# A change to a kernel

A Trainium2 kernel in Tile. Each change is traced through the code before it is run; then its result is given, and at the end why.

## The inputs

From the reference program:

~~~python
D_MODEL = 1024
BATCH = 1
SEQ = 1024
DEPTH = 2
DEC_BATCH = 1
DEC_SEQ = 32
PAST_LEN = 512
CHUNK = 64
N_A_LAYERS = DEPTH // 2
N_B_LAYERS = DEPTH - N_A_LAYERS
D_RNN = 1408
N_RG_BLOCKS = 16
RG_BLOCK = D_RNN // N_RG_BLOCKS
CONV_W = 4
LRU_C = 8.0
N_HEADS = 16
N_KV_HEADS = 4
HEAD_DIM = 64
GROUP = N_HEADS // N_KV_HEADS
WINDOW = 128
WINDOW_CHUNKS = WINDOW // CHUNK
ROPE_THETA = 10000.0
EPS = 1e-6
kernel_name = "yoco_rglru_swa_sink_stream_step"
_drawn_inputs = setup_inputs
def setup_inputs(seed: int = 0) -> dict:
    key = jax.random.key(seed)
    ks = jax.random.split(key, 32)
    f32 = jnp.float32
    nrm = lambda k, shape, s: jax.random.normal(k, shape, f32) * s
    u = jax.random.uniform(ks[20], (N_A_LAYERS, D_RNN), f32, 0.9, 0.999)
    a0 = u ** (1.0 / LRU_C)
    lru_lambda = jnp.log(a0) - jnp.log1p(-a0)
    return {
        "x_prompt": nrm(ks[0], (BATCH, SEQ, D_MODEL), 1.0),
        "x_sample": nrm(ks[1], (DEC_BATCH, DEC_SEQ, D_MODEL), 1.0),
        "state_conv": nrm(ks[2], (N_A_LAYERS, DEC_BATCH, CONV_W - 1, D_RNN), 1.0),
        "state_rnn": nrm(ks[3], (N_A_LAYERS, DEC_BATCH, D_RNN), 0.5),
        "cache_k": nrm(ks[4], (DEC_BATCH, WINDOW, N_KV_HEADS, HEAD_DIM), 1.0),
        "cache_v": nrm(ks[5], (DEC_BATCH, WINDOW, N_KV_HEADS, HEAD_DIM), 1.0),
        "norm_pre_a": 1.0 + nrm(ks[6], (N_A_LAYERS, D_MODEL), 0.02),
        "w_in_a": nrm(ks[7], (N_A_LAYERS, D_MODEL, 2 * D_RNN), D_MODEL ** -0.5),
        "conv_w_a": nrm(ks[8], (N_A_LAYERS, CONV_W, D_RNN), CONV_W ** -0.5),
        "conv_b_a": nrm(ks[9], (N_A_LAYERS, D_RNN), 0.01),
        "w_gate_r": nrm(ks[10], (N_A_LAYERS, N_RG_BLOCKS, RG_BLOCK, RG_BLOCK), RG_BLOCK ** -0.5),
        "b_gate_r": nrm(ks[11], (N_A_LAYERS, D_RNN), 0.01),
        "w_gate_i": nrm(ks[12], (N_A_LAYERS, N_RG_BLOCKS, RG_BLOCK, RG_BLOCK), RG_BLOCK ** -0.5),
        "b_gate_i": nrm(ks[13], (N_A_LAYERS, D_RNN), 0.01),
        "lru_lambda": lru_lambda,
        "w_out_a": nrm(ks[14], (N_A_LAYERS, D_RNN, D_MODEL), D_RNN ** -0.5),
        "norm_post_a": 1.0 + nrm(ks[15], (N_A_LAYERS, D_MODEL), 0.02),
        "norm_kv": 1.0 + nrm(ks[16], (D_MODEL,), 0.02),
        "w_kv": nrm(ks[17], (D_MODEL, 2 * N_KV_HEADS * HEAD_DIM), D_MODEL ** -0.5),
        "norm_pre_b": 1.0 + nrm(ks[18], (N_B_LAYERS, D_MODEL), 0.02),
        "w_in_b": nrm(ks[19], (N_B_LAYERS, D_MODEL, 2 * N_HEADS * HEAD_DIM), D_MODEL ** -0.5),
        "attn_sinks": nrm(ks[21], (N_B_LAYERS, N_HEADS), 0.5),
        "w_out_b": nrm(ks[22], (N_B_LAYERS, N_HEADS * HEAD_DIM, D_MODEL), (N_HEADS * HEAD_DIM) ** -0.5),
        "norm_post_b": 1.0 + nrm(ks[23], (N_B_LAYERS, D_MODEL), 0.02),
    }
def setup_inputs(seed=0):
    import zlib
    import numpy as np
    out = dict(_drawn_inputs(seed))
    spreads = {}
    factors = {'b_gate_r': 8.0,
     'b_gate_i': 8.0,
     'norm_post_a': 3.101,
     'norm_kv': 2.819,
     'norm_pre_b': 3.649,
     'attn_sinks': 64.0,
     'norm_post_b': 17.281}
    for name, (base, spread) in spreads.items():
        noise = np.random.default_rng([zlib.crc32(name.encode()), seed]).standard_normal(out[name].shape)
        drawn = base * np.exp(spread * noise) if base else spread * noise
        out[name] = __import__('jax').numpy.asarray(drawn.astype(out[name].dtype))
    for name, factor in factors.items():
        out[name] = (out[name] * factor).astype(out[name].dtype)
    return out
~~~

## The kernel

This version passes the check below. Parts that the changes do not touch are left out, as marked.

~~~python
from contextlib import ExitStack
import numpy as np
import concourse.bass as bass
import concourse.tile as tile
from concourse import mybir
from concourse.masks import make_identity
F32 = mybir.dt.float32
F32R = mybir.dt.float32r
AF = mybir.ActivationFunctionType
ALU = mybir.AluOpType
AX = mybir.AxisListType
PSUM = bass.MemoryType.PSUM
DRAM = bass.MemoryType.DRAM
P = 128
SEQ, DEC = 1024, 32
TOK = SEQ + DEC
GAP = 3
S0 = SEQ + GAP
W = 1060
EPS = 1e-6
NEG = -1e30
KD = 8
MR = 11
NSA = [(0, 384), (384, 768), (768, W)]
NSB = [(0, 384), (384, 768), (768, TOK)]
OUT = [[(0, 384)], [(384, 768), (SEQ, TOK)], [(768, SEQ)]]
YC = [(0, 384), (384, 800)]
NP_A = 12
BLK = 88
def _neighbours(t):
    left, right = (P * t) % BLK, -(P * (t + 1)) % BLK
    out = []
    if t and left:
        out.append((t - 1, P - left, left))
    if t < MR - 1 and right:
        out.append((t + 1, 0, right))
    return out
PACKED, NATIVE = [], []
for _t in range(MR):
    _n = _neighbours(_t)
    _small = _n if sum(n for _, _, n in _n) <= 64 else [min(_n, key=lambda e: e[2])]
    PACKED.append(_small)
    NATIVE.append(next((s for s, _, _ in _n if s not in [e[0] for e in _small]), None))
DUAL = [t for t in range(MR) if NATIVE[t] is not None and PACKED[t][0][2] <= 60]
def _dual(t):
    (s, r0, n), = PACKED[t]
    (f, f0, m), = [e for e in _neighbours(t) if e[0] != s]
    k = P - m
    return [[(f, f0, m, 1), (s, r0, k, 0)], [(s, r0 + k, n - k, 0), (s, r0, n, 1), (s, r0, n, 0)]]
def width(parts):
    return sum(c1 - c0 for c0, c1 in parts)
def trunk(tc, A):
    with ExitStack() as ctx:
        _trunk(ctx, tc, tc.nc, A)
def _trunk(ctx, tc, nc, A):
    V, S, G = nc.vector, nc.scalar, nc.gpsimd
    def pool(name, side="left", bufs=1, **kw):
        return ctx.enter_context(tc.tile_pool(name=name, bufs=bufs, side=side, **kw))
    cst = pool("cst")
    dram = ctx.enter_context(tc.tile_pool(name="dram", bufs=1, space=DRAM))
    psctx = ExitStack()
    psum = psctx.enter_context(tc.tile_pool(name="psum", bufs=8, space=PSUM))
    ring = pool("ring")
    def urgent(offset=300):
        return tc.high_priority(offset=offset)
    def pin(i, on=True):
        return tc.keep_in_program_order(i) if on else i
    def bank(name, tag="mm", bufs=None):
        return psum.tile([P, 512], F32, tag=tag, name=name, bufs=bufs or nbank)
    nbank = 8
    GAIN_ACT = ('qA0', 'qB0', 'kA', 'kB')
    HI_DVE = ('ina13', 'ina14')
    LO_POOL = ('ina3', 'ina4', 'ina5', 'gate0', 'gate1')
    ones = cst.tile([P, P], F32, name="ones")
    V.memset(ones, 1.0 / 1024.0)
    epst = cst.tile([P, 1], F32, name="epst")
    V.memset(epst, EPS)
    wps = bank("warmup")
    for i in range(9):
        nc.tensor.matmul(wps[:, :P], ones, ones, start=True, stop=True)
    warm = cst.tile([P, 1], F32, name="warm")
    S.activation(warm, epst, AF.Tanh)
    gains = cst.tile([P, 5 * KD], F32, name="gains")
    nc.scalar.dma_start(gains, A["gains"])
    pa = cst.tile([P, MR, NP_A], F32, name="pa")
    convst = cst.tile([P, MR, 2, 3], F32, name="convst")
    rnnst = cst.tile([P, MR, 2], F32, name="rnnst")
    hscr = dram.tile([MR, P, W], F32, name="hscr")
    def g_of(which, k):
        return gains[:, which * KD + k:which * KD + k + 1]
    def split(dst_hi, dst_lo, src, lo_eng=None, hi_dve=False, behind=False):
        if hi_dve:
            V.tensor_copy(dst_hi, src)
        else:
            pin(S.activation(dst_hi, src, AF.Copy), behind)
        (lo_eng or V).tensor_tensor(dst_lo, src, dst_hi.bitcast(F32), op=ALU.subtract)
    def split_scaled(dst_hi, dst_lo, src, gain, behind=False):
        pin(S.activation(dst_hi, src, AF.Copy, scale=gain), behind)
        V.scalar_tensor_tensor(dst_lo, src, gain, dst_hi.bitcast(F32), op0=ALU.mult, op1=ALU.subtract)
    def weights(src, kn, name, gain=None):
        out = []
        for k0 in range(0, kn, 4):
            kk = min(4, kn - k0)
            if name == "kA":
                raw = late.tile([P, 4, P], F32, tag="raw", bufs=2, name=f"raw_{name}_{k0}")
            else:
                raw = ring.tile([P, 4, P], F32, tag="raw", bufs=4, name=f"raw_{name}_{k0}")
            nc.sync.dma_start(raw[:, :kk, :], src[:, k0:k0 + kk, :])
            if gain is not None and name not in GAIN_ACT:
                with urgent():
                    pin(G.tensor_tensor(raw[:, :kk, :], raw[:, :kk, :],
                                        gains[:, gain * KD + k0:gain * KD + k0 + kk].unsqueeze(2).to_broadcast([P, kk, P]),
                                        op=ALU.mult), name in ("qA1", "qB1"))
            hi = ring.tile([P, 4, P], F32R, tag="whi", bufs=6, name=f"whi_{name}_{k0}")
            lo = ring.tile([P, 4, P], F32R, tag="wlo", bufs=6, name=f"wlo_{name}_{k0}")
            with urgent():
                if name in GAIN_ACT:
                    for i in range(kk):
                        split_scaled(hi[:, i, :], lo[:, i, :], raw[:, i, :], g_of(gain, k0 + i))
                else:
                    split(hi[:, :kk, :], lo[:, :kk, :], raw[:, :kk, :], G if name in LO_POOL else None, name in HI_DVE)
            out += [(hi[:, i, :], lo[:, i, :]) for i in range(kk)]
        return out
    def mm3(ps, ws, xs, last=True, mid=None, behind=False):
        n = len(ws)
        for i, ((wh, wl), (xh, xl)) in enumerate(zip(ws, xs)):
            if mid and i == n // 2:
                mid()
            pin(nc.tensor.matmul(ps, wh, xh, start=i == 0, stop=False), behind and i == 0 or mid and i == n // 2)
            nc.tensor.matmul(ps, wh, xl, start=False, stop=False)
            nc.tensor.matmul(ps, wl, xh, start=False, stop=last and i == n - 1)
    def rsqrt_of(dst, sq, tmp_pool, nm, n):
        ps = bank(f"ss_{nm}")
        for i, x in enumerate(sq):
            pin(nc.tensor.matmul(ps[:, :n], ones, x, start=i == 0, stop=i == len(sq) - 1))
        y = tmp_pool(f"y_{nm}")
        t = tmp_pool(f"t_{nm}")
        S.activation(y, ps[:, :n], AF.Abs_reciprocal_sqrt, bias=epst, scale=1.0)
        V.scalar_tensor_tensor(t, ps[:, :n], EPS, y, op0=ALU.add, op1=ALU.mult)
        V.scalar_tensor_tensor(t, t, -0.5, y, op0=ALU.mult, op1=ALU.mult)
        V.scalar_tensor_tensor(dst, t, 1.5, y, op0=ALU.add, op1=ALU.mult)
    xctx = ExitStack()
    xpool = xctx.enter_context(tc.tile_pool(name="xpool", bufs=1, side="left"))
    rs = xpool.tile([P, W], F32, name="rs")
    xhi = [xpool.tile([P, W], F32R, name=f"xhi{k}") for k in range(KD)]
    xlo = [xpool.tile([P, W], F32R, name=f"xlo{k}") for k in range(KD)]
    bctx = ExitStack()
    rows = bctx.enter_context(tc.tile_pool(name="rows", bufs=1, side="right"))
    NROW, NS = 24, 3
    def row(name, dt=F32, w=W + 3):
        return rows.tile([P, W + 3], dt, tag="row", bufs=NROW, name=name)[:, :w]
    wts = {}
    def prep_in(m):
        wts[m] = weights(A["w_in_a"][m], KD, f"ina{m}")
    def x_of(c0, c1):
        return [(xhi[k][:, c0:c1], xlo[k][:, c0:c1]) for k in range(KD)]
    conv, chl, ext, gw, pack = {}, {}, {}, {}, {}
    def branch_mm(t, ns=(0, 1, 2), mid=None, behind=False):
        if t not in ext:
            ext[t] = row(f"ext{t}")
            G.memset(ext[t][:, 0:3], 0.0)
        banks = []
        for n in ns:
            c0, c1 = NSA[n]
            ps = bank(f"br{t}_{n}")
            mm3(ps[:, :c1 - c0], wts[t], x_of(c0, c1), mid=mid, behind=behind)
            banks.append((n, ps))
        return banks
    def branch_evac(t, banks):
        for n, ps in banks:
            c0, c1 = NSA[n]
            with urgent():
                V.tensor_tensor(ext[t][:, 3 + c0:3 + c1], ps[:, :c1 - c0], rs[:, c0:c1], op=ALU.mult)
    def branch_conv(t, n=None):
        c0, c1 = (0, W) if n is None else NSA[n]
        e = ext[t]
        if c0 == 0:
            conv[t] = row(f"conv{t}", w=W)
            chl[t] = (row(f"chi{t}", F32R, W), row(f"clo{t}", F32R, W))
        if c1 == W:
            G.tensor_copy(convst[:, t, 0, :], e[:, SEQ:SEQ + 3])
            G.tensor_copy(convst[:, t, 1, :], e[:, S0 + DEC:S0 + DEC + 3])
            G.tensor_copy(e[:, S0:S0 + 3], pa[:, t, 9:12])
            del ext[t]
        c = conv[t][:, c0:c1]
        pin(S.activation(c, e[:, c0:c1], AF.Identity, bias=pa[:, t, 4:5], scale=pa[:, t, 0:1]), n == 0)
        for k in (1, 2, 3):
            V.scalar_tensor_tensor(c, e[:, c0 + k:c1 + k], pa[:, t, k:k + 1], c, op0=ALU.mult, op1=ALU.add)
        if n is not None:
            split(*(x[:, c0:c1] for x in chl[t]), c)
    ident = cst.tile([P, P], F32, name="ident")
    make_identity(nc, ident)
    stat = cst.tile([P, 4, 9], F32, name="stat")
    G.memset(stat[:, 0, 8:9], 1.0)
    for c0, c1 in ((SEQ, S0), (S0 + DEC, W)):
        G.memset(rs[:, c0:c1], 0.0)
    wraw = [ring.tile([P, 4, P], F32, tag="raw", bufs=4, name=f"raw_ina0_{k0}") for k0 in (0, 4)]
    def x_load(n, k):
        c0, c1 = NSA[n]
        st = row(f"xst{n}_{k}", w=2 * (c1 - c0)).rearrange("p (k c) -> p k c", k=2)
        nc.sync.dma_start(st, A["xT"][k:k + 2].rearrange("k p c -> p k c")[:, :, c0:c1])
        return st
    def w_split(key, raws):
        wts[key] = []
        for i, raw in enumerate(raws):
            hi = ring.tile([P, 4, P], F32R, tag="whi", bufs=6, name=f"whi_{key}_{i}")
            lo = ring.tile([P, 4, P], F32R, tag="wlo", bufs=6, name=f"wlo_{key}_{i}")
            split(hi, lo, raw)
            wts[key] += [(hi[:, j, :], lo[:, j, :]) for j in range(4)]
    nc.scalar.dma_start(pa, A["pa"])
    nc.sync.dma_start(wraw[0], A["w_in_a"][0][:, 0:4, :])
    stages = {(0, 0): x_load(0, 0)}
    nc.sync.dma_start(wraw[1], A["w_in_a"][0][:, 4:8, :])
    for k in (2, 4, 6):
        stages[0, k] = x_load(0, k)
    w_split(0, wraw)
    def x_split(n, behind=False):
        c0, c1 = NSA[n]
        for k in range(KD):
            raw = stages[n, k - k % 2][:, k % 2, :]
            split_scaled(xhi[k][:, c0:c1], xlo[k][:, c0:c1], raw, g_of(0, k), behind and k == 0)
    def x_rows(n):
        out = []
        for t in range(3 * n, 3 * n + 3):
            xr = row(f"xr{t}", w=1024)
            nc.sync.dma_start(xr[:P if t < 8 else DEC], A["xr"][t * P:min(t * P + P, TOK)])
            out.append(xr)
        return out
    diag = row("diag", w=W)
    def x_stat(n, rows_):
        s, y, m, r = (stat[:, i, 3 * n:3 * n + 3] for i in range(4))
        with urgent():
            for t, xr in zip(range(3 * n, 3 * n + 3), rows_):
                k = P if t < 8 else DEC
                pin(S.activation(xr[:k], xr[:k], AF.Square, accum_out=stat[:k, 0, t:t + 1]), t in (0, 3))
            S.activation(y, s, AF.Abs_reciprocal_sqrt, bias=epst, scale=1.0 / 1024.0)
            V.tensor_scalar(m, s, 1.0 / 1024.0, EPS, op0=ALU.mult, op1=ALU.add)
            V.tensor_tensor(m, m, y, op=ALU.mult)
            V.scalar_tensor_tensor(m, m, -0.5, y, op0=ALU.mult, op1=ALU.mult)
            V.scalar_tensor_tensor(r, m, 1.5, y, op0=ALU.add, op1=ALU.mult)
            for i, t in enumerate(range(3 * n, 3 * n + 3)):
                k = P if t < 8 else DEC
                V.tensor_scalar(diag[:k, t * P:t * P + k], ident[:k, :k], stat[:k, 3, t:t + 1], None, op0=ALU.mult)
    def x_norm(n):
        ps = bank(f"rs{n}")
        for i, t in enumerate(range(3 * n, 3 * n + 3)):
            m = P if t < 8 else DEC
            pin(nc.tensor.matmul(ps[:, i * P:i * P + m], ones[:m], diag[:m, t * P:t * P + m], start=True, stop=True))
        with urgent():
            if n < 2:
                S.activation(rs[:, NSA[n][0]:NSA[n][1]], ps[:, :384], AF.Copy, scale=1024.0)
            else:
                S.activation(rs[:, 768:SEQ], ps[:, :256], AF.Copy, scale=1024.0)
                S.activation(rs[:, S0:S0 + DEC], ps[:, 256:256 + DEC], AF.Copy, scale=1024.0)
        for m in range(NS):
            branch_evac(m, open_[n][m])
        for m in range(NS):
            branch_conv(m, n)
    open_ = {0: [], 1: [], 2: []}
    def first_mm(n, m, mid=None, behind=False):
        if n == 0 and m:
            prep_in(m)
        open_[n].append(branch_mm(m, (n,), mid, behind))
    x_split(0)
    for m in range(NS):
        first_mm(0, m)
    for k in range(0, KD, 2):
        stages[1, k] = x_load(1, k)
    xr = [x_rows(0)]
    for k in range(0, KD, 2):
        stages[2, k] = x_load(2, k)
    xr += [x_rows(1), x_rows(2)]
    x_split(1)
    x_stat(0, xr[0])
    x_split(2, True)
    x_stat(1, xr[1])
    for n in (1, 2):
        for m in range(NS):
            first_mm(n, m, (lambda: x_norm(n - 1)) if m == 2 - n else None, m == 3 - n)
        if n == 1:
            x_stat(2, xr[2])
    prep_in(NS)
    first = branch_mm(NS, (0,), lambda: x_norm(2))
    sp = rows.tile([P, 6, MR], F32, name="sp")
    lam = pa[:, :, 7]
    e1, e2, e3, e4 = (sp[:, i, :] for i in range(4))
    nsp, psp = sp[:, 4, :], sp[:, 5, :]
    hb = rows.tile([P, 2, MR], F32, name="hb")
    S.activation(e1, lam, AF.Relu, scale=-1.0)
    S.activation(e2, lam, AF.Abs)
    S.activation(e2, e2, AF.Exp, scale=-1.0)
    G.tensor_scalar(e3, e2, 2.0, None, op0=ALU.add)
    V.reciprocal(e3, e3)
    G.tensor_tensor(e2, e2, e3, op=ALU.mult)
    G.tensor_tensor(e3, e2, e2, op=ALU.mult)
    G.tensor_scalar(e4, e3, 1.0 / 17.0, 1.0 / 15.0, op0=ALU.mult, op1=ALU.add)
    for d in (13.0, 11.0, 9.0, 7.0, 5.0, 3.0, 1.0):
        G.tensor_tensor(e4, e4, e3, op=ALU.mult)
        G.tensor_scalar(e4, e4, 1.0 / d, None, op0=ALU.add)
    G.tensor_tensor(e4, e4, e2, op=ALU.mult)
    G.tensor_scalar(e4, e4, 2.0, None, op0=ALU.mult)
    G.tensor_tensor(e4, e1, e4, op=ALU.add)
    G.tensor_scalar(nsp, e4, -4.0, None, op0=ALU.mult)
    G.tensor_scalar(psp, e4, 4.0, None, op0=ALU.mult)
    G.tensor_scalar(hb[:, 0, :], pa[:, :, 5], 0.5, None, op0=ALU.mult)
    G.tensor_scalar(hb[:, 1, :], pa[:, :, 6], 0.5, None, op0=ALU.mult)
    def prep_gate(t):
        w = gw[t] = weights(A["wg"][t], 4 + 2 * (NATIVE[t] is not None) + 2 * (t in DUAL), f"gate{t}")
        if t in DUAL:
            n = PACKED[t][0][2]
            for g in range(2):
                wh, wl = w[6 + g]
                with urgent():
                    V.tensor_copy(wh[64:64 + n], wl[64:64 + n])
    def pack_rows(t):
        if t in DUAL:
            pack[t] = []
            for i, pieces in enumerate(_dual(t)):
# ... lines 319 to 332 left out
    def gates(t):
# ... lines 334 to 336 left out
        for g in range(2):
            r = row(f"g{g}_{t}", w=W)
            ri.append(r)
            ws, src = [w[g]], [t]
            if NATIVE[t] is not None and t not in DUAL:
                ws.append(w[4 + g])
                src.append(NATIVE[t])
            for n, (c0, c1) in enumerate(NSA):
                ps = bank(f"gt{t}_{g}_{n}")[:, :c1 - c0]
                mm3(ps, ws, [(chl[s][0][:, c0:c1], chl[s][1][:, c0:c1]) for s in src], last=False)
                if t in DUAL:
                    for x in w[4 + g]:
                        nc.tensor.matmul(ps, x, chl[NATIVE[t]][0][:, c0:c1], start=False, stop=False)
                    for i, (pk, kp) in enumerate(packed):
                        nc.tensor.matmul(ps, w[2 + 4 * i + g][0][:kp], pk[:kp, c0:c1], start=False, stop=i == 1)
                else:
                    pk, kp = packed
                    nc.tensor.matmul(ps, w[2 + g][0][:kp], pk[:kp, c0:c1], start=False, stop=False)
                    nc.tensor.matmul(ps, w[2 + g][1][:kp], pk[:kp, c0:c1], start=False, stop=True)
                with urgent():
                    S.activation(r[:, c0:c1], ps, AF.Tanh, bias=hb[:, g, t:t + 1], scale=0.5)
        return ri
# ... lines 359 to 369 left out
        V.scalar_tensor_tensor(u, u, 1.0, r, op0=ALU.add, op1=ALU.mult)
        c = conv.pop(t)
        V.scalar_tensor_tensor(i, i, 1.0, c, op0=ALU.add, op1=ALU.mult)
        half[t] = (a, i, u)
    def recur_2(t):
        a, i, u = half.pop(t)
        pin(S.activation(u, u, AF.Sqrt), t == 8)
        if t < 7:
            S.activation(warm, u[:, 0:1], AF.Tanh)
        V.scalar_tensor_tensor(i, i, 0.5, u, op0=ALU.mult, op1=ALU.mult)
        G.tensor_copy(i[:, S0 - 1:S0], pa[:, t, 8:9])
        h = u
        V.tensor_tensor_scan(h, a, i, 0.0, ALU.mult, ALU.add)
        G.tensor_copy(rnnst[:, t, 0:1], h[:, SEQ - 1:SEQ])
        G.tensor_copy(rnnst[:, t, 1:2], h[:, S0 + DEC - 1:S0 + DEC])
        nc.sync.dma_start(hscr[t], h)
    half = {}
    SQ_POOL = (7, 8, 9, 10)
    def recur(t, ri):
        recur_1(t, ri)
        for x in (t,) if t < 8 else (8, 9, 10) if t == 10 else ():
            recur_2(x)
    gq = {}
    def gate_mm(m):
        gq[m] = []
        for n, (c0, c1) in enumerate(NSA):
            ps = bank(f"gb{m}_{n}")
            mm3(ps[:, :c1 - c0], wts[MR + m], x_of(c0, c1))
            gq[m].append(ps)
        del wts[MR + m]
    GATES_AT = ((), (), (), (0,), (1,), (2,), (3,), (4,), (5,), (6,), (7,), (8, 9, 10))
    for t in range(MR):
# ... lines 402 to 408 left out
        if t == 3:
            branch_evac(4, branch_mm(4, (0, 1)))
        with urgent():
            if t >= NS:
                branch_conv(t)
            if t >= 1:
                prep_gate(t - 1)
        ri = [gates(i) for i in GATES_AT[t]]
        with urgent():
            if t >= NS:
                split(*chl[t], conv[t], behind=True)
            if t >= 1:
                pack_rows(t - 1)
# ... lines 422 to 432 left out
    units = ctx.enter_context(tc.tile_pool(name="units", bufs=1, side="right", reuse_waits="tile"))
    NU, NV, NN = 44, 18, 3
    def unit(name, dt=F32, w=384):
        return units.tile([P, 416], dt, tag="u", bufs=NU, name=name)[:, :w]
    def norm_tile(name, w):
        return units.tile([P, 416], F32, tag="n", bufs=NN, name=name)[:, :w]
    def part(name, w):
        if w > 288:
            return unit(name, F32R, w)
        return units.tile([P, 288], F32R, tag="v", bufs=NV, name=name)[:, :w]
    yraw, yhl, hs = {}, {}, {}
    LATE = (9, 10)
    def load_h(m):
        for n, (c0, c1) in enumerate(NSA):
            hs[m, n] = unit(f"h{m}_{n}", w=c1 - c0)
            (nc.sync if m else nc.gpsimd).dma_start(hs[m, n], hscr[m][:, c0:c1])
    gut = {}
    def gate_evac(m, ns=(0, 1, 2)):
        for n in ns:
            c0, c1 = NSA[n]
            w = c1 - c0
            gut[m, n] = u, t = unit(f"u{m}_{n}", w=w), unit(f"t{m}_{n}", w=w)
            with urgent():
                V.tensor_tensor(u, gq[m][n][:, :w], rs[:, c0:c1], op=ALU.mult)
            S.activation(t, u, AF.Tanh, scale=0.5)
    def gate_post(m):
        for n in range(3):
# ... lines 460 to 464 left out
            V.scalar_tensor_tensor(t, t, 1.0, u, op0=ALU.add, op1=ALU.mult)
            y = unit(f"y{m}_{n}", w=wb) if m in LATE else u[:, :wb]
            if n < 2:
                V.scalar_tensor_tensor(y, t, 0.5, h, op0=ALU.mult, op1=ALU.mult)
            else:
                V.scalar_tensor_tensor(y[:, :256], t[:, :256], 0.5, h[:, :256], op0=ALU.mult, op1=ALU.mult)
                V.scalar_tensor_tensor(y[:, 256:], t[:, 256 + GAP:256 + GAP + DEC], 0.5,
                                       h[:, 256 + GAP:256 + GAP + DEC], op0=ALU.mult, op1=ALU.mult)
            if m in LATE:
                yraw[m, n] = y
            else:
                yhl[m, n] = (part(f"yh{m}_{n}", wb), part(f"yl{m}_{n}", wb))
                split(*yhl[m, n], y)
        del gq[m]
    def prep_outa(gi, m):
        wts[f"{gi}_{m}"] = weights(A["w_out_a"][m], MR, f"outa{gi}_{m}")
    LAG = 5
# ... lines 482 to 497 left out
    tabs = kctx.enter_context(tc.tile_pool(name="tabs", bufs=1, side="left", reuse_waits="tile"))
    cos, sin = tabs.tile([P, TOK], F32, name="cos"), tabs.tile([P, TOK], F32, name="sin")
    r1 = tabs.tile([P, TOK], F32, name="r1")
    nc.scalar.dma_start(cos, A["cos"])
    nc.scalar.dma_start(sin, A["sin"])
    kvp = kctx.enter_context(tc.tile_pool(name="kvp", bufs=1, side="left", reuse_waits="tile"))
    lctx = ExitStack()
    late = lctx.enter_context(tc.tile_pool(name="late", bufs=1, side="left", reuse_waits="tile"))
    NT = 12 + 6 * len(LATE)
    for n in range(3):
        for m in LATE:
            w = NSB[n][1] - NSB[n][0]
            hl = [late.tile([P, 384], F32R, tag="t", bufs=NT, name=f"y{x}{m}_{n}")[:, :w] for x in "hl"]
            split(*hl, yraw.pop((m, n)))
            yhl[m, n] = tuple(hl)
    def tmp(name, w=384):
        return late.tile([P, 384], F32, tag="t", bufs=NT, name=name)[:, :w]
    AHEAD = {(1, 0): 1, (1, 1): 1, (1, 2): 0, (4, 0): 0, (4, 1): 0}
    xn = {}
    x1scr = dram.tile([KD, P, TOK], F32, name="x1scr")
    def load_parts(dst, src, parts):
        o = 0
        for c0, c1 in parts:
            nc.sync.dma_start(dst[:, o:o + c1 - c0], src[:, c0:c1])
            o += c1 - c0
    def post_norm(n, zs, acc, gain):
        if gain == 4:
            src, parts = x1scr, OUT[n]
        else:
            src, parts = A["xT"], [NSB[n]] if n < 2 else [(768, SEQ), (S0, S0 + DEC)]
        w = width(parts)
        rest = [unit(f"res{gain}_{n}_{m}", w=w) for m in range(KD)]
        for m, res in enumerate(rest):
            load_parts(res, src[m], parts)
# ... lines 532 to 536 left out
        def scaled(m):
            if m < KD:
                pin(V.tensor_tensor(zs[m], zs[m], r, op=ALU.mult), gain == 4 or n < 2)
        for m in range(ahead):
            scaled(m)
# ... lines 542 to 545 left out
    def square_sum(sums, z, key, i, w, up=0):
        q = unit(f"q{key}_{i}", w=w)
        with urgent(up):
            S.activation(q, z, AF.Square)
        if i and i not in TERMS.get(key, ()):
            G.tensor_tensor(sums[0], sums[0], q, op=ALU.add)
        else:
            sums.append(q)
    TERMS = {"p1_2": (7,)}
    def norms_a(n, zs, acc):
# ... lines 556 to 558 left out
        for m in post_norm(n, zs, acc, 1):
            if m >= 0:
                xn[m, n] = (part(f"xh{m}_{n}", w), part(f"xl{m}_{n}", w))
                split(*xn[m, n], zs[m])
                nc.scalar.dma_start(x1scr[m][:, c0:c1], zs[m])
                square_sum(acc1, zs[m], f"x1_{n}", m, w)
# ... lines 565 to 568 left out
    def pump(steps):
        for i in steps:
            next(na[int(i)], None)
    NORM_AT = ((), ("0", "00", "00", "00", "00", "", "", ""), ("1", "11", "110", "1", "1", "", "", ""))
    NORM_KV = (("1122", "1" + "2" * 8), ("", ""), ("2", ""))
    korder = [k for k in range(MR) if k not in LATE] + list(LATE)
    REUSE = 2
# ... lines 576 to 580 left out
    for n, order in enumerate(orders):
        zs, acc = {}, []
        w = NSB[n][1] - NSB[n][0]
        for i, m in enumerate(order):
            if i + 1 < KD and f"{n}_{order[i + 1]}" not in wts:
                prep_outa(n, order[i + 1])
            ws = wts[f"{n}_{m}"]
            if n < 2 and i >= KD - REUSE:
                wts[f"{n + 1}_{m}"] = ws
            ps = bank(f"oa{m}_{n}")[:, :w]
            mm3(ps, [ws[k] for k in korder], [yhl[k, n] for k in korder])
            z = tmp(f"z{m}_{n}") if n < 2 else late.tile([P, 288], F32, tag="z", bufs=KD, name=f"z{m}_{n}")
            with urgent(600):
                S.activation(z, ps, AF.Copy, scale=g_of(1, m))
            zs[m] = z
# ... lines 596 to 601 left out
    kscr = dram.tile([4, P, 1280], F32, name="kscr")
    vscr = dram.tile([10, P, 512], F32, name="vscr")
    qscr = dram.tile([4, 4, P, TOK], F32, name="qscr")
    ogscr = dram.tile([6, P, TOK], F32, name="ogscr")
    def att_tile(name, shape, dt, tag, bufs):
        return att.tile([P] + shape, dt, tag=tag, bufs=bufs, name=name)
    def kv_tile(name, shape, dt, tag, bufs=1):
        return kvp.tile([P] + shape, dt, tag=tag, bufs=bufs, name=name)
    def quad(name):
        return kv_tile(name, [4, 384], F32R, "quad")
    def x1_of(c0, c1):
        n = next(i for i in range(3) if NSB[i][0] <= c0 < NSB[i][1])
        o = NSB[n][0]
        return [(xn[k, n][0][:, c0 - o:c1 - o], xn[k, n][1][:, c0 - o:c1 - o]) for k in range(KD)]
    def mm3_steps(ps, ws, xs, every=6):
        n, c = len(ws), 0
        for i, ((wh, wl), (xh, xl)) in enumerate(zip(ws, xs)):
            for l, r in ((wh, xh), (wh, xl), (wl, xh)):
                nc.tensor.matmul(ps, l, r, start=c == 0, stop=c == 3 * n - 1)
                c += 1
                if c % every == 0 and c < 3 * n:
                    yield
    def rope(n, wA, wB, nm, norm=None):
# ... lines 625 to 629 left out
        yield from mm3_steps(pb_, wB, x1_of(c0, c1))
        if norm is not None:
            norm()
        t = [unit(f"rp{i}{nm}", w=w) for i in range(4)]
        for i, (p, tab) in enumerate(((pa_, cos), (pb_, sin), (pb_, cos), (pa_, sin))):
            V.tensor_tensor(t[i], p, tab[:, c0:c1], op=ALU.mult)
# ... lines 636 to 640 left out
    def run(gen):
        for _ in gen:
            pass
    def halves(nm, a, b, w):
        q = quad(f"quad{nm}")
        for i, x in enumerate((a, b)):
            split(q[:, i, :w], q[:, 2 + i, :w], x)
        return q
    def k_block(n, wA, wB, norm):
        nm = f"k{n}"
        c0, c1 = NSB[n]
        for step, _ in enumerate(rope(n, wA, wB, nm, norm)):
            if n and step in (3, 6):
                v_block(3 * n - 3 + step // 4, vrows[n - 1])
        a, b = rope_out.pop(nm)
# ... lines 656 to 659 left out
        else:
            nc.sync.dma_start(dst[:, :, c0:SEQ], q[:, :, :256].bitcast(F32))
            nc.sync.dma_start(dst[:, :, 1152:1184], q[:, :, 256:256 + DEC].bitcast(F32))
            for i, x in enumerate((a, b)):
                nc.sync.dma_start(A["o_k"][i], x[:, 128:256 + DEC])
    def prep_m(key, src, kn, gain):
        wts[key] = weights(src, kn, f"{key}", gain=gain)
    def v_pack(nm, src, m):
        v = kv_tile(f"v{nm}", [4, 2, 64], F32R, "vpk", 2)
        s4 = src.rearrange("p (g d) -> p g d", g=4)
        split(v[:m, :, 0, :], v[:m, :, 1, :], s4)
        return v
    def v_rows(n):
        c0, c1 = NSB[n]
        out = []
        for i in range(2):
            ps = bank(f"vc{n}_{i}")[:, :c1 - c0]
            mm3(ps, wts[f"v{i}"], x1_of(c0, c1))
            u = unit(f"vc{n}_{i}", w=c1 - c0)
            with urgent():
                V.tensor_tensor(u, ps, r1[:, c0:c1], op=ALU.mult)
            out.append(u)
            if n and i == 0:
                v_block(3 * n - 1, vrows[n - 1])
        return out
    def v_block(t, rows_):
        m = P if t < 8 else DEC
        c0 = (t - t // 3 * 3) * P
        ps = bank(f"v{t}")[:m, :256]
        for i, u in enumerate(rows_):
            pin(nc.tensor.transpose(ps[:, i * P:(i + 1) * P], u[:, c0:c0 + m], ident))
        v = v_pack(t, ps, m)
        nc.sync.dma_start(vscr[t if t < 8 else 9][:m], v[:m].rearrange("p g x d -> p (g x d)").bitcast(F32))
        if t >= 7:
            f = unit(f"vf{t}")
            S.activation(f[:m, :256], ps, AF.Copy)
            nc.sync.dma_start(A["o_v"][(t - 7) * P:(t - 7) * P + m], f[:m, :256])
    vrows = {}
    def prep_v():
        wts["v0"], wts["v1"] = [], []
        for i in range(4):
            raw = ring.tile([P, 2, 256], F32, tag="raw", bufs=4, name=f"raw_v{i}")
            nc.sync.dma_start(raw, A["wv"][:, 2 * i:2 * i + 2, :])
            for j in range(2):
                hl = [late.tile([P, 384], F32R, tag="t", bufs=NT, name=f"w{x}_v{i}_{j}")[:, :256] for x in "hl"]
                split_scaled(*hl, raw[:, j, :], g_of(2, 2 * i + j))
                for m in range(2):
                    wts[f"v{m}"].append(tuple(x[:, m * P:m * P + P] for x in hl))
    for i, nm in enumerate(("kA", "kB")):
        prep_m(nm, A["w_k"][i], KD, 2)
    ck = unit("ck")
    nc.scalar.dma_start(ck[:, :256], A["ck"])
    cq = halves("ck", ck[:, :128], ck[:, 128:256], 128)
    nc.scalar.dma_start(kscr.rearrange("x p c -> p x c")[:, :, SEQ:SEQ + 128], cq[:, :, :128].bitcast(F32))
    cv = unit("cv")
    nc.scalar.dma_start(cv[:, :256], A["cv"])
    cvp = v_pack("c", cv[:, :256], P)
    nc.sync.dma_start(vscr[8], cvp.rearrange("p g x d -> p (g x d)").bitcast(F32))
    zero = kv_tile("zero", [512], F32, "oh")
    G.memset(zero, 0.0)
    nc.sync.dma_start(vscr[9][DEC:], zero[:P - DEC])
    nc.scalar.dma_start(kscr.rearrange("x p c -> p x c")[:, :, 1184:1280],
                        zero[:, :384].rearrange("p (x c) -> p x c", x=4))
# ... lines 723 to 737 left out
    for nm in ("kA", "kB", "v0", "v1"):
        del wts[nm]
    psctx.close()
    psum = ctx.enter_context(tc.tile_pool(name="psum_b", bufs=3, space=PSUM, reuse_waits="tile"))
# ... lines 742 to 744 left out
    att = actx.enter_context(tc.tile_pool(name="att", bufs=1, side="left", reuse_waits="tile"))
    QU, KU, VU, SG, TT = {}, {}, {}, {}, {}
    def q_block(g, n):
        nm = f"q{g}_{n}"
# ... lines 749 to 755 left out
        if n == 2:
            QS[g] = att_tile(f"QS{g}", [4, DEC], F32R, "QS", 2)
        for x in range(4):
            nc.sync.dma_start(QU[g, n][32 * x:32 * x + 32, :, :w].bitcast(F32),
# ... lines 760 to 763 left out
    ON_ACT = (2, 3)
    OG_AT = ((0, 1, 2), (3, 4, 5), ())
    PER, NORM_B = (6, 6, 6, 6), (2, 1, 1, 2, 2, 2, 0, 0)
    KB0 = (0, 256, 640)
    KB1 = (384, 768, 1280)
    def load_kv(g, n):
        KU[g, n] = att_tile(f"K{g}_{n}", [2, 640], F32R, "K", 2)
        VU[g, n] = att_tile(f"V{g}_{n}", [5, 128], F32R, "V", 2)
        w = KB1[n] - KB0[n]
        for dup in range(2):
            for half in range(2):
                p0 = dup * 64 + half * 32
                pin(nc.sync.dma_start(KU[g, n][p0:p0 + 32, :, :w].bitcast(F32),
                                      kscr.rearrange("(l f) p c -> p l f c", l=2)[32 * g:32 * g + 32, :, half, KB0[n]:KB1[n]]),
                    g == 0 and n > 0)
        t0, t1 = KB0[n] // P, KB1[n] // P
        nc.sync.dma_start(VU[g, n][:, :t1 - t0, :].bitcast(F32),
                            vscr.rearrange("t p c -> p t c")[:, t0:t1, g * 128:g * 128 + 128])
    def gate_block(m, n):
        c0, c1 = NSB[n]
        w = c1 - c0
        ps = bank(f"gB{m}_{n}")[:, :w]
        yield from mm3_steps(ps, wts[f"g{m}"], x1_of(c0, c1))
        t, u = unit(f"sg{m}_{n}", w=w), unit(f"su{m}_{n}", w=w)
        with urgent():
            V.tensor_tensor(u, ps, r1[:, c0:c1], op=ALU.mult)
        S.activation(t, u, AF.Tanh, scale=0.5)
        V.scalar_tensor_tensor(t, t, 1.0, u, op0=ALU.add, op1=ALU.mult)
        SG[m, n] = t
        yield
    QS = {}
    def stage_s(g, j):
# ... lines 796 to 799 left out
        nm = f"{g}_{j}"
# ... lines 801 to 808 left out
        pt = att_tile(f"P{nm}", [4, 258], F32, "P", 2)
        S.activation(pt[:, :nh, w:w + 1], nsnk[:, sk].unsqueeze(2), AF.Copy)
        for h0 in range(0, nh, 2):
            sb = bank(f"S{nm}_{h0}", "S", 2)
            for h in range(h0, min(h0 + 2, nh)):
                q = QS[g].rearrange("p h c -> p (h c)") if smp else QU[g, n][:, h, P * j - NSB[n][0]:P * j - NSB[n][0] + P]
                s = sb[:, (h - h0) * 256:(h - h0) * 256 + 256]
                for hl in range(2):
                    pin(nc.tensor.matmul(s, q, KU[g, n][:, hl, ks], start=hl == 0, stop=hl == 1), g == 0 and j == 0)
            for h in range(h0, min(h0 + 2, nh)):
                V.tensor_tensor_reduce(pt[:, h, :w], sb[:, (h - h0) * 256:(h - h0) * 256 + w], msk,
# ... lines 820 to 823 left out
        return dict(P=pt, nh=nh, nk=nk, t0=t0, n=n, nm=nm, smp=smp, w=w, rsum=rsum, rl=rl)
    def stage_n(st, behind=True):
        pt, w, rl = st["P"], st["w"], st["rl"]
        V.reciprocal(rl, st["rsum"])
        for h in range(st["nh"]):
            if h in ON_ACT:
                pin(S.activation(pt[:, h, :w], pt[:, h, :w], AF.Copy, scale=rl[:, h:h + 1]), behind and h == ON_ACT[0])
            else:
                V.tensor_scalar(pt[:, h, :w], pt[:, h, :w], rl[:, h:h + 1], None, op0=ALU.mult)
    def stage_t(st):
        nm, w = st["nm"], st["nh"] * P
        st["p"] = []
        for kt in range(st["nk"]):
            tb = bank(f"T{nm}_{kt}", "T", 2)[:, :w]
            for h in range(st["nh"]):
                nc.tensor.transpose(tb[:, h * P:(h + 1) * P], st["P"][:, h, kt * P:(kt + 1) * P], ident)
            hl = [att_tile(f"p{x}{nm}_{kt}", [512], F32R, "p" + x, 2)[:, :w] for x in "hl"]
            split(*hl, tb)
            st["p"].append(hl)
    def stage_o(g, j, st):
        n, w, nk = st["n"], st["nh"] * P, st["nk"]
        ob = bank(f"O{st['nm']}", "O", 1)[:, :w]
        for kt in range(nk):
            for i, x in enumerate(st["p"][kt]):
                nc.tensor.matmul(ob, VU[g, n][:, st["t0"] + kt, :], x, start=kt + i == 0, stop=kt == nk - 1 and i == 1)
        half = kv_tile(f"oh{st['nm']}", [512], F32, "oh")
        S.activation(half[:64, :w], ob[64:128], AF.Copy)
        q = w // 4
        c0 = 256 if st["smp"] else P * j - NSB[n][0]
        if (g, n) not in TT:
            TT[g, n] = [unit(f"T{g}_{n}_{i}", w=NSB[n][1] - NSB[n][0]) for i in range(2)]
        for h in range(4):
            V.tensor_tensor(TT[g, n][h // 2][64 * (h % 2):64 * (h % 2) + 64, c0:c0 + q],
                            ob[:64, h * q:(h + 1) * q], half[:64, h * q:(h + 1) * q], op=ALU.add)
    ogl = {}
    def finish_og(g, n):
        for i in range(2):
            t, m = TT[g, n][i], 2 * g + i
            V.scalar_tensor_tensor(t, t, 0.5, SG.pop((m, n)), op0=ALU.mult, op1=ALU.mult)
            if g < 3:
                nc.scalar.dma_start(ogscr[m][:, NSB[n][0]:NSB[n][1]], t)
            else:
                ogl[m, n] = t
        del TT[g, n]
    V_AT = {(0, 6): 6, (1, 6): 7, (2, 6): 8}
    for nm, mi in (("qA0", 0), ("qB0", 1)):
        prep_m(nm, A["w_in_b"][mi], KD, 3)
    for n in range(3):
        for step, _ in enumerate(q_block(0, n)):
# ... lines 873 to 893 left out
    def load_og(m, n):
        w = width(OUT[n])
        oghl[m, n] = (part(f"ogh{m}_{n}", w), part(f"ogl{m}_{n}", w))
        if m < 6:
            raw = unit(f"ogr{m}_{n}", w=w)
            load_parts(raw, ogscr[m], OUT[n])
            split(*oghl[m, n], raw)
            return
        o = 0
        for c0, c1 in OUT[n]:
            i = min(c0 // 384, 2)
            split(*(x[:, o:o + c1 - c0] for x in oghl[m, n]), ogl[m, i][:, c0 - NSB[i][0]:c1 - NSB[i][0]], behind=n == 2 and m == 6)
            o += c1 - c0
    def prep_outb(n, m):
        if m < KD:
            prep_m(f"ob{n}_{m}", A["w_out_b"][m], KD, None)
    def out_b(n):
# ... lines 911 to 917 left out
        for m in range(KD):
            prep_outb(n, m + 1)
            ps = bank(f"obm{m}_{n}")[:, :w]
            yield from mm3_steps(ps, wts.pop(f"ob{n}_{m}"), [oghl[k, n] for k in range(KD)])
            z = unit(f"zb{m}_{n}", w=w)
            square_sum(accb[n], ps, f"p4_{n}", m, w)
            S.activation(z, ps, AF.Copy, scale=g_of(4, m))
# ... lines 925 to 931 left out
    def norm_b(n):
        for m in post_norm(n, zb[n], accb[n], 4):
            if m >= 0:
                nc.sync.dma_start(A["o_y"][m][:, YC[n][0]:YC[n][1]], zb[n][m])
            yield
    for g in range(4):
# ... lines 938 to 942 left out
        for j in range(9):
            if j < 8:
                st[j + 1] = stage_s(g, j + 1)
            if g == 0 and j == 0:
                for _ in range(2):
                    next(fil)
            stage_t(st[j])
            if j < 8:
                stage_n(st[j + 1])
            for _ in range(per - (g == 3 and j > 6)):
                next(fil, None)
            stage_o(g, j, st.pop(j))
            while todo and j >= (2, 5, 8)[todo[0]] and (2 * g + 1, todo[0]) in SG:
                finish_og(g, todo.pop(0))
        if g == 3:
# ... lines 958 to 966 left out
    fin = ctx.enter_context(tc.tile_pool(name="fin", bufs=1, side="left", reuse_waits="tile"))
    T_AT = ((), (), (), (0, 1), (2, 3), (4, 5), (6, 7), ())
    wt = {}
    def fin_tile(name, w, tag, dt=F32, bufs=1):
        return fin.tile([P, w], dt, tag=tag, bufs=bufs, name=name)[:, :w]
    def prep_t(c, k):
        raw = ring.tile([P, 4, P], F32, tag="raw", bufs=4, name=f"raw_t{c}_{k}").rearrange("p a b -> p (a b)")
        nc.sync.dma_start(raw, A["w_out_t"][c, k])
        if c and k < 6:
            wt[c, k] = tuple(ring.tile([P, 4, P], F32R, tag=f"w{x}", bufs=6, name=f"wt{x}{c}_{k}").rearrange("p a b -> p (a b)")
                             for x in ("hi", "lo"))
        else:
            wt[c, k] = tuple(fin_tile(f"wt{x}{c}_{k}", 512, "wt" + x, F32R, 10) for x in "hl")
        split(*wt[c, k], raw, behind=c == 1)
    def out_t():
        gpost = fin_tile("gpost", 1024, "gpost", bufs=1)
        nc.sync.dma_start(gpost, A["gpost"])
        x1t = fin.tile([P, KD, 256], F32, name="x1t")
        nc.sync.dma_start(x1t, x1scr.rearrange("m p c -> p m c")[:, :, 768:SEQ])
        sm = fin.tile([P, 2, 8], F32, name="smt")
# ... lines 987 to 993 left out
        def residual(t):
            for c in range(2):
                xt[t, c] = bank(f"xt{t}_{c}", "ST"[t], 2)
                for i in range(4):
                    nc.tensor.transpose(xt[t, c][:, i * P:(i + 1) * P], x1t[:, 4 * c + i, t * P:(t + 1) * P], ident)
        for c in range(2):
            for t in range(2):
                s0, s1, ms, y, r, s2 = (sm[:, t, i:i + 1] for i in range(6))
                parts = [(0, 256, s2), (256, 512, s1)] if c and t else [(0, 512, s1 if c else s0)]
                for a, b, acc in parts:
                    ps = bank(f"ot{t}_{c}_{a}")[:, :b - a]
# ... lines 1005 to 1010 left out
                    V.tensor_tensor(zt[t][:, c * 512 + a:c * 512 + b], ps, gpost[:, c * 512 + a:c * 512 + b], op=ALU.mult)
                    if acc is s2:
                        V.scalar_tensor_tensor(s0, s2, 1.0 / 1024.0, s0, op0=ALU.mult, op1=ALU.add)
                if c == 1:
# ... lines 1015 to 1026 left out
    for m in out_b(1):
        if m is not None:
            for _ in range(NORM_B[m]):
                next(nb, None)
# ... lines 1031 to 1033 left out
    for i, _ in enumerate(out_t()):
# ... lines 1035 to 1037 left out
def layout(i):
# ... lines 1039 to 1041 left out
    xT[:, :, :SEQ] = xp.T.reshape(KD, P, SEQ)
    xT[:, :, S0:S0 + DEC] = xs.T.reshape(KD, P, DEC)
    def mtiles(w):
        k, m = w.shape
        return np.ascontiguousarray(w.reshape(k // P, P, m // P, P).transpose(2, 1, 0, 3))
    def chan(v):
        return v.reshape(-1, P).T
# ... lines 1049 to 1055 left out
    for g, name in enumerate(("w_gate_r", "w_gate_i")):
# ... lines 1057 to 1059 left out
        for t in range(MR):
            cols = slice(t * P, t * P + P)
            wg[t, :, 0, g] = full[cols, cols]
            rows_ = np.concatenate([full[s * P + r0:s * P + r0 + n, cols] for s, r0, n in PACKED[t]])
            wg[t, :2 * len(rows_), 1, g] = np.concatenate([rows_, rows_])
            if NATIVE[t] is not None:
                wg[t, :, 2, g] = full[NATIVE[t] * P:NATIVE[t] * P + P, cols]
            if t in DUAL:
                for j, pieces in zip((1, 3), _dual(t)):
                    rows_ = np.concatenate([full[s * P + r0:s * P + r0 + n, cols] for s, r0, n, _ in pieces])
                    wg[t, :, j, g] = 0
                    wg[t, :len(rows_), j, g] = rows_
    out["wg"] = wg.reshape(MR, P, 8, P)
    out["w_out_a"] = mtiles(i["w_out_a"][0])
# ... lines 1074 to 1088 left out
    inv = np.float32(10000.0) ** (-np.arange(32, dtype=f) / np.float32(32))
    pos = np.concatenate([np.arange(SEQ), 512 + np.arange(DEC)]).astype(f)
    ang = (pos[:, None] * inv[None, :].astype(f)).astype(f)
    out["cos"] = np.ascontiguousarray(np.tile(np.cos(ang.astype(np.float64)).astype(f).T, (4, 1)))
    out["sin"] = np.ascontiguousarray(np.tile(np.sin(ang.astype(np.float64)).astype(f).T, (4, 1)))
    return out
_OUTS = {"o_y": (KD, P, 800), "o_yt": (2, P, 1024), "o_conv": (P, MR, 2, 3), "o_rnn": (P, MR, 2), "o_k": (2, P, 160), "o_v": (160, 256)}
def kernel(**inputs):
# ... lines 1097 to 1100 left out
    A = {k: nc.dram_tensor(k, a.shape, mybir.dt.from_np(a.dtype), kind="ExternalInput").ap() for k, a in arrays.items()}
    for k, shape in _OUTS.items():
        A[k] = nc.dram_tensor(k, shape, F32, kind="ExternalOutput").ap()
    with tile.TileContext(nc, schedule_with_timeline_sim=True) as tc:
        trunk(tc, A)
    r = run_bass_kernel_spmd(nc, [arrays], core_ids=[0]).results[0]
# ... lines 1107 to 1116 left out
~~~

## The check

Each version is built for the chip and then run in the instruction-level simulator with its race detector on. The run must end, and the outputs must be finite and agree with the reference within bounds. A version can fail by a data race, a semaphore race, a deadlock, NaN or inf, wrong values, a read of memory that it has not written, or a refusal by the build. The simulator fills memory that was never written with NaN and refuses most reads of bytes that still belong to an earlier tile. Tile gives a tile its slot at its first write; tiles of one tag take their slots in the order in which the code first writes them, while other ready work may be reordered; a deadlock over slots is found when the kernel is built.

## Change 1, to the kernel above

~~~diff
--- before.py
+++ after.py
@@ -71,8 +71,11 @@
     GAIN_ACT = ('qA0', 'qB0', 'kA', 'kB')
     HI_DVE = ('ina13', 'ina14')
     LO_POOL = ('ina3', 'ina4', 'ina5', 'gate0', 'gate1')
-    ones = cst.tile([P, P], F32, name="ones")
-    V.memset(ones, 1.0 / 1024.0)
+    ones_r = cst.tile([P, P], F32R, name="ones")
+    fill = ring.tile([P, 4, P], F32, tag="raw", bufs=4, name="fill")[:, 0, :]
+    V.memset(fill, 1.0 / 1024.0)
+    V.tensor_copy(ones_r, fill)
+    ones = ones_r.bitcast(F32)
     epst = cst.tile([P, 1], F32, name="epst")
     V.memset(epst, EPS)
     wps = bank("warmup")
@@ -132,7 +135,11 @@
     def rsqrt_of(dst, sq, tmp_pool, nm, n):
         ps = bank(f"ss_{nm}")
         for i, x in enumerate(sq):
-            pin(nc.tensor.matmul(ps[:, :n], ones, x, start=i == 0, stop=i == len(sq) - 1))
+            hl = [unit(f"q{y}{nm}_{i}", F32R, n) for y in "hl"]
+            with urgent(600):
+                split(*hl, x)
+            for y in hl:
+                pin(nc.tensor.matmul(ps[:, :n], ones_r, y, start=i == 0 and y is hl[0], stop=i == len(sq) - 1 and y is hl[1]))
         y = tmp_pool(f"y_{nm}")
         t = tmp_pool(f"t_{nm}")
         S.activation(y, ps[:, :n], AF.Abs_reciprocal_sqrt, bias=epst, scale=1.0)
@@ -239,13 +246,13 @@
             V.scalar_tensor_tensor(m, m, -0.5, y, op0=ALU.mult, op1=ALU.mult)
             V.scalar_tensor_tensor(r, m, 1.5, y, op0=ALU.add, op1=ALU.mult)
             for i, t in enumerate(range(3 * n, 3 * n + 3)):
-                k = P if t < 8 else DEC
-                V.tensor_scalar(diag[:k, t * P:t * P + k], ident[:k, :k], stat[:k, 3, t:t + 1], None, op0=ALU.mult)
+                k, c = P if t < 8 else DEC, t % 8 * P
+                V.tensor_scalar(diag[:k, c:c + P], ones[:k], stat[:k, 3, t:t + 1], None, op0=ALU.mult)
     def x_norm(n):
         ps = bank(f"rs{n}")
         for i, t in enumerate(range(3 * n, 3 * n + 3)):
-            m = P if t < 8 else DEC
-            pin(nc.tensor.matmul(ps[:, i * P:i * P + m], ones[:m], diag[:m, t * P:t * P + m], start=True, stop=True))
+            m, c = P if t < 8 else DEC, t % 8 * P
+            pin(nc.tensor.transpose(ps[:, i * P:i * P + m], diag[:m, c:c + P], ident[:m, :m]))
         with urgent():
             if n < 2:
                 S.activation(rs[:, NSA[n][0]:NSA[n][1]], ps[:, :384], AF.Copy, scale=1024.0)
~~~

### Trace

1. The hunks, in order.
 - Hunk 1: `ones` becomes an F32R tile `ones_r` in `cst`. It is filled by a copy from `fill`, a slice of a ring tile (tag `raw`, 4 slots), and `ones` is its F32 bitcast.
 - Hunk 2: in `rsqrt_of`, each `x` of `sq` is split into two F32R tiles from `unit` (tag `u`, `NU` = 44 slots). Two matmuls per term go into the `ss_` bank.
 - Hunk 3: `x_stat` writes `diag[:k, c:c+P]` with `c = t % 8 * P`, as ones times a per-partition statistic. `x_norm` transposes that block into the `rs` bank.

2. Hunk 1, bytes and writers. `V.memset(fill, ...)` writes `[:, 0, :]`, and `V.tensor_copy(ones_r, fill)` reads exactly that part. The warm-up matmuls read `ones` after it. 1/1024 is a power of two, so narrowing to F32R loses nothing. Both tiles are in SBUF with 4-byte elements, legal for VectorE and TensorE.

3. Does `fill` jam tag `raw`? First writes run `fill`, `wraw[0]`, `wraw[1]`, then the weights of ina1. `fill` has one reader, the copy, which waits for nothing but the memset. Its slot comes back early. Closed.

4. Hunk 3, indices. For t = 0, c = 0; for t = 3, c = 384; for t = 7, c = 896, ending at 1024 of 1060 columns. For t = 8, k = 32 and c = 0, so `diag[:32, 0:128]` overwrites part of block 0. Is block 0 read first? The loop calls `x_norm(0)` inside n = 1 (at m = 1), and `x_stat(2, xr[2])` follows that n's inner loop. The transpose of block 0 therefore precedes the overwrite in code, and Tile orders that write after read.

5. Values. Block t holds `stat[j]/1024` along row j. The transpose gives `out[p, j] = stat[j]/1024` on all 128 partitions, and the evacuation multiplies by 1024. For t = 8 the input is [32, 128] with `ident[:32, :32]`, giving [128, 32] at columns 256:288, exactly what `ps[:, 256:256 + DEC]` reads. `ident` is made before these calls. All operands are F32, and the output is an fp32 PSUM slice.

6. Hunk 2, arithmetic. `start` is true only for the first `hi`, `stop` only for the last `lo`. The Trainium skill's PSUM page says a first matmul clears bits over the bank and later ones add; here there is one open group in the bank. `hi + lo` against an exact 1/1024 keeps accuracy. Widths are 384, 288 or 416, and a `u` tile has 416 columns. The later `y = tmp_pool(...)` rebinds the loop name after its last use.

7. Scope: `unit` is defined after `rsqrt_of` but in the same function. The visible producers of `sq` (`square_sum`) themselves call `unit`, so calls fed by them come after the definition.

8. Slots of tag `u`. `part` takes a `u` slot when `w > 288`. So `xn[m, 0]` and `xn[m, 1]` (384 wide) each take 8 × 2 = 16 slots, while `xn[m, 2]` (288) goes to tag `v`. `x1_of` reads all of `xn` in the K, V, Q and gate blocks, so none of those 32 slots returns during the norms.

9. First trip, `norms_a(0)` during order n = 1: `yhl[k, 1]` for nine non-late k is 18 slots, `rest` 8, sums 2, new pair 2: 30. The pair is gone before the `xn` parts are written, as those need the scale. Fits.

10. Middle trip, `norms_a(1)` during n = 2: `xn` of n = 0 is 16, `rest` 8, sums about 2, pair 2: about 28. Fits.

11. Last trip, `norms_a(2)`. `NORM_AT[1]` gives generator 0 nine steps. Counted in these strings alone, `NORM_AT[2]` gives generator 1 seven and generator 0 a tenth. `NORM_KV[0]` is `"1122"` then `"1" + "2" * 8`: counted in the strings alone, generator 1 reaches nine, generator 2 runs two, and only then comes generator 1's tenth. A ten-step generator fits one `m = -1` step, eight tiles, and a last step reducing `acc1`. On that reading, all 16 parts of n = 1 exist after nine steps and the sum `x1_1` is still unread.

12. Count at generator 2's `rsqrt_of`, on that reading. `xn` 32. `rest = [unit(...) for m in range(KD)]`, loaded before the scale exists, 8. `TERMS = {"p1_2": (7,)}` leaves two sums, 2. The pending `x1_1`, 1. Total 43 of 44, so the earlier version fits. The first new `hi` takes slot 44, and `lo` needs a 45th.

13. Who could release one? `rest` is read only after the scale, which needs this reduction. The first `p1_2` sum is also read by the subtraction writing `lo`. The second is split after it. `x1_1` is split later in code, into `u` tiles that must be first-written after this `lo`. `xn` is kept for projections whose outputs come later. Nothing frees, so the build would find a slot cycle.

14. What is unseen: parts of `post_norm` and `norms_a` are left out, so the exact place of the yields is not printed. If generator 1's ninth step stops one tile earlier, the count is 16 + 14 + 1 remaining `rest` + 1 sum + 8 + 2 = 42. The pair then makes exactly 44 and fits. The third entry `("2", "")` gives generator 2 an eleventh step, which suggests the step count differs by n and leaves this open.

15. Another place: `norm_b(0)` beside `out_b(1)`. `oghl` 16, `zb` 8, `rest` 8, sums 2, a new z 1, leftover `ogl` 2, pair 2: about 39. Fits.

16. Weighing. Hunks 1 and 3 close on printed lines. Hunk 2 adds two tiles to a tag with an unchanged `NU` of 44, where the likeliest step placement already fills 43. The forecast is a deadlock over `u` slots at build, in the last first-stage norm. The alternative is a pass with the tag exactly full, should the hidden yields fall one tile earlier.

Verdict before the run: it deadlocks (chance of passing: 42 in 100).

### Result

The version deadlocked.

~~~text
DeadlockException: Deadlock detected!
Tile whi_qB0_0_5964 (needed by I-5966, InstActivation from kernel.py::101) is waiting for a slot of tag 'whi' of pool 'ring' (bufs=6); all of that tag's slots are held by whi_kA_0_5239, whi_kA_4_5251, whi_kB_0_5263, whi_kB_4_5275, whi_qA0_0_5940, whi_qA0_4_5952.
Tile qlp1_2_0_5449 (needed by I-5451, InstTensorTensor from kernel.py::99) is waiting for a slot of tag 'u' of pool 'units' (bufs=44); all of that tag's slots are held by qhp1_2_0_5448, qp1_2_0_4762, qp1_2_7_5231, qx1_1_0_4843, res1_2_0_5422, res1_2_1_5423, res1_2_2_5424, res1_2_3_5425, res1_2_4_5426, res1_2_5_5427, res1_2_6_5428, res1_2_7_5429, xh0_0_4310, xh0_1_4838, xh1_0_4319, xh1_1_4847, xh2_0_4386, xh2_1_4914, xh3_0_4396, xh3_1_4924, xh4_0_4463, xh4_1_5006, xh5_0_4473, xh5_1_5073, xh6_0_4540, xh6_1_5405, xh7_0_4549, xh7_1_5414, xl0_0_4311, xl0_1_4839, xl1_0_4320, xl1_1_4848, xl2_0_4387,  [cut]
Tile raw_g1_0_6299 (needed by I-6300, InstDMACopy from kernel.py::111) is waiting for a slot of tag 'raw' of pool 'ring' (bufs=4); all of that tag's slots are held by raw_g0_0_6285, raw_g0_4_6292, raw_qB0_0_5962, raw_qB0_4_5974.
If the tiles on a line above must be live at the same time, raise bufs= for their tag or give some of them another tag.
  line 1111, in kernel: with tile.TileContext(nc, schedule_with_timeline_sim=True) as tc:
~~~

## Trying a fix

Step 12 found this: `qlp1_2_0` wants a 45th `u` slot. The printed holders include `qhp1_2_0`, two `qp1_2` sums, `qx1_1_0` and eight `res1_2`; the list is cut. The 288-wide pair should use `part`, hence tag `v`, where `yhl[k, 2]` has finished.

~~~diff
--- before.py
+++ after.py
@@ -136,5 +136,5 @@
         ps = bank(f"ss_{nm}")
         for i, x in enumerate(sq):
-            hl = [unit(f"q{y}{nm}_{i}", F32R, n) for y in "hl"]
+            hl = [part(f"q{y}{nm}_{i}", n) for y in "hl"]
             with urgent(600):
                 split(*hl, x)
~~~

Tag `u` keeps 43 tiles at the `p1_2` reduction. Tag `v` has 18 slots: the nine `yhl[k, 2]` pairs are spent by then, and the later `x1_2` pair joins 16 `xn` parts, making exactly 18. The 384-wide `x1_1` pair stays in `u`, where 32 parts, what is left of the eight `rest` tiles, its sum, the pair and the two `vc0` tiles of `v_rows(0)` likely make 44. The hidden yields and a full tag are the main risks; no space is added. Chance of passing: 77 in 100.

The patched version passed the check.

The patched version passed, though it was not run on a chip. This confirms that moving the 288-wide pairs to tag `v` cures the fault: both splits and both matmuls per term stay, and the pairs only share the 18 slots of `v`. The counts of 44 in `u` and 18 in `v` rest partly on left-out yields, and a pass does not prove them. Raising `NU` is the other remedy that the message names; it costs space, and whether that space is there was not tried.

## Why change 1 failed

The rule that decides the case is that a tile waits until its tag has a free slot, and that a slot is free only after its tile's last use; it comes from the message and the check's description. A cycle forms when each holder's last use lies behind the blocked first write. That holds for `qhp1_2_0` too: the subtraction in `split` that writes `qlp1_2_0` reads it. Before the change the matmul read `x` directly, so this reduction took no `u` slot of its own and one stayed spare.

On a chip. The build stops while the instructions are being ordered, so no program exists and nothing reaches a chip.

The trace in hindsight. The forecast was right, and by the real cause. Steps 12 and 13 decided it, and both hold. Recounted: generator 2 gets 2 + 8 + 1 = 11, and the alternative in step 14 is 16 + 14 + 1 + 1 + 8 + 2 = 42.

Steps 11 and 14 rested on the left-out yields of `post_norm` and `norms_a`. The failing run settles that doubt: `qx1_1_0` and the eight `xh` parts of n = 1 are printed as held. The list is cut after 33 of the 44 names, and the 11 missing ones are just as many as the `xl` parts from `xl2_1` to `xl7_1`, so all 16 parts of n = 1 were held. Step 15's count of 39 leans on left-out lines of `out_b`. The failing build stopped over the earlier norm; the patched version passed with the 384- and 416-wide pairs still in `u`, which agrees with step 15's conclusion but does not show the count.

To carry over. When a change adds tiles to a shared tag inside a helper called at several places, count that tag's live tiles at the fullest call, and check whether any holder can be released before the new tiles are all written.
